# A change to a kernel

A Trainium2 kernel in Tile. Each change is traced through the code before it is run; then its result is given, and at the end why.

## The inputs

From the reference program:

~~~python
D_MODEL = 1024
BATCH = 1
SEQ = 512
DEPTH = 1
DEC_BATCH = 8
DEC_SEQ = 8
PAST_LEN = 2048
PAGE_SIZE = 128
D_CONV = D_MODEL
CONV_WIDTH = 3
HEAD_DIM = 64
N_HEADS = D_MODEL // HEAD_DIM
N_KV_HEADS = 4
GROUP = N_HEADS // N_KV_HEADS
WINDOW = 128
BLOCK = WINDOW
D_FF = 2816
Q_WIDTH = N_HEADS * HEAD_DIM
KV_WIDTH = N_KV_HEADS * HEAD_DIM
IN_WIDTH = 3 * D_CONV + Q_WIDTH + 2 * KV_WIDTH + 2 * D_MODEL
RMS_EPS = 1e-6
NEG_INF = -1e30
kernel_name = 'hybrid_conv_swa_sink_convffn_adaln_step'
_drawn_inputs = setup_inputs
def setup_inputs(seed: int = 0) -> dict:
    key = jax.random.key(seed)
    ks = jax.random.split(key, 24)
    f32 = jnp.float32
    def nrm(k, shape, scale=1.0):
        return jax.random.normal(k, shape, f32) * scale
    buf_len = min(WINDOW, PAST_LEN)
    return {
        'x_prompt': nrm(ks[0], (BATCH, SEQ, D_MODEL)),
        'x_sample': nrm(ks[1], (DEC_BATCH, DEC_SEQ, D_MODEL)),
        'c_prompt': nrm(ks[2], (BATCH, D_MODEL)),
        'c_sample': nrm(ks[3], (DEC_BATCH, D_MODEL)),
        'state_conv': nrm(ks[4], (DEPTH, DEC_BATCH, CONV_WIDTH - 1, D_CONV)),
        'cache_k_win': nrm(ks[5], (DEPTH, DEC_BATCH, buf_len, N_KV_HEADS, HEAD_DIM)),
        'cache_v_win': nrm(ks[6], (DEPTH, DEC_BATCH, buf_len, N_KV_HEADS, HEAD_DIM)),
        'state_ffn_conv': nrm(ks[7], (DEPTH, DEC_BATCH, CONV_WIDTH - 1, D_FF)),
        'norm1_g': 1.0 + nrm(ks[8], (DEPTH, D_MODEL), 0.01),
        'norm2_g': 1.0 + nrm(ks[9], (DEPTH, D_MODEL), 0.01),
        'w_ada': nrm(ks[10], (DEPTH, D_MODEL, 6 * D_MODEL), 0.3 * D_MODEL ** -0.5),
        'b_ada': nrm(ks[11], (DEPTH, 6 * D_MODEL), 0.01),
        'w_in': nrm(ks[12], (DEPTH, D_MODEL, IN_WIDTH), D_MODEL ** -0.5),
        'conv_w': nrm(ks[13], (DEPTH, CONV_WIDTH, D_CONV), CONV_WIDTH ** -0.5),
        'w_conv_out': nrm(ks[14], (DEPTH, D_CONV, D_MODEL), D_CONV ** -0.5),
        'attn_sinks': nrm(ks[15], (DEPTH, N_HEADS)),
        'w_attn_out': nrm(ks[16], (DEPTH, Q_WIDTH, D_MODEL), Q_WIDTH ** -0.5),
        'w_mix_out': nrm(ks[17], (DEPTH, D_MODEL, D_MODEL), D_MODEL ** -0.5),
        'w_up': nrm(ks[18], (DEPTH, D_MODEL, 2 * D_FF), D_MODEL ** -0.5),
        'ffn_conv_w': nrm(ks[19], (DEPTH, CONV_WIDTH, D_FF), CONV_WIDTH ** -0.5),
        'w_down': nrm(ks[20], (DEPTH, D_FF, D_MODEL), D_FF ** -0.5),
        'final_g': 1.0 + nrm(ks[21], (D_MODEL,), 0.01),
    }
def setup_inputs(seed=0):
    import zlib
    import numpy as np
    out = dict(_drawn_inputs(seed))
    spreads = {}
    factors = {'norm1_g': 11.233,
     'norm2_g': 180.612,
     'b_ada': 2.934,
     'attn_sinks': 200.0,
     'final_g': 160.653,
     'state_conv': 8.0,
     'state_ffn_conv': 5.763,
     'w_attn_out': 6.271}
    for name, (base, spread) in spreads.items():
        noise = np.random.default_rng([zlib.crc32(name.encode()), seed]).standard_normal(out[name].shape)
        drawn = base * np.exp(spread * noise) if base else spread * noise
        out[name] = __import__('jax').numpy.asarray(drawn.astype(out[name].dtype))
    for name, factor in factors.items():
        out[name] = (out[name] * factor).astype(out[name].dtype)
    return out
~~~

## The kernel

This version passes the check below. Parts that the changes do not touch are left out, as marked.

~~~python
from contextlib import ExitStack
import numpy as np
import concourse.bass as bass
import concourse.tile as tile
from concourse import mybir
from concourse._compat import with_exitstack
from concourse.masks import make_identity
F32 = mybir.dt.float32
F32R = mybir.dt.float32r
AF = mybir.ActivationFunctionType
ALU = mybir.AluOpType
AX = mybir.AxisListType
P = 128
D = 1024
NK = D // P
SEQ = 512
NB = 8
NT = SEQ + 64
GRP = [(0, 256), (256, 576)]
NKV = 4
HD = 64
FF = 2816
NF = FF // P
FCH = [(0, 8), (8, 16), (16, 22)]
# ... lines 25 to 30 stand in the diff
W_BUFS = 4
S_BUFS = 5
HT = NT // 2
NORM2 = 5, 0, 3, 1, 3
WARM = 2, 5
PAIR_LOW = {2: "sums1", 3: "al", 4: "dl", 5: "sums2", 6: "bl"}
PAIR_HIGH = {2: "ah", 3: "dh", 5: "bh", 6: "ch"}
CND, CNS, CIND, CSL, CEND = 0, 256, 768, 772, 776
# ... lines 39 to 51 left out
        at = CNS + q * 2 * P
# ... lines 53 to 61 left out
def step_kernel(ctx: ExitStack, tc: tile.TileContext, ins: dict, outs: list):
# ... lines 63 to 67 left out
    wp = ctx.enter_context(tc.tile_pool(name="wp", bufs=3))
# ... lines 69 to 76 left out
    def slot(s, dt=F32, shape=None):
        return ap_.tile(shape or [P, NT], dt, tag="a", name=nm(s))
    def mmps():
        return pm.tile([P, 1024], F32, tag="mm", name=nm("mm"))
    def aux():
        return pa.tile([P, 512], F32, tag="aux", name=nm("aux"))
    pinned = []
    class InOrder:
        def __init__(self, engine):
            self.engine = engine
        def __getattr__(self, name):
            def call(*args, **kwargs):
                done = getattr(self.engine, name)(*args, **kwargs)
                return tc.keep_in_program_order(done) if self in pinned else done
# ... lines 91 to 94 left out
    pinned += [pe, act, dve, pool]
# ... lines 96 to 100 left out
    def sv(t):
        return t[:, 512:576]
    def b8(t):
        return t.rearrange("p (b t) -> p b t", b=8)
# ... lines 105 to 109 left out
    def split_slot(src, s):
        hi, lo = slot(s + "h", F32R), slot(s + "l", F32R)
        split(hi, lo, src)
        return hi, lo
    def load_w(src, nk):
        raw = wp.tile([P, nk, P], F32, tag="raw", name=nm("raw"), bufs=W_BUFS)
        sync.dma_start(raw, src)
        return raw
    def split_w(raw):
        nk = raw.shape[1]
        hi = wp.tile([P, nk, P], F32R, tag="whi", name=nm("whi"), bufs=S_BUFS)
        lo = wp.tile([P, nk, P], F32R, tag="wlo", name=nm("wlo"), bufs=S_BUFS)
        split(hi, lo, raw)
        return (lambda k: hi[:, k, :]), (lambda k: lo[:, k, :])
    def w_split(raw):
        hi, lo = (wp.tile([P, NK, P], F32R, tag=t, name=nm(t), bufs=S_BUFS) for t in ("whi", "wlo"))
        act.activation(hi, raw, AF.Copy)
        low = lambda: dve.tensor_tensor(out=lo, in0=raw, in1=hi.bitcast(F32), op=ALU.subtract)
        return ((lambda k: hi[:, k, :]), (lambda k: lo[:, k, :])), low
    def w_split_adding(raw):
        hi, lo = (wp.tile([P, NK, P], F32R, tag=t, name=nm(t), bufs=S_BUFS) for t in ("whi", "wlo"))
        act.activation(hi, raw, AF.Copy)
        def low():
            act.activation(lo, raw, AF.Copy, scale=-1.0)
            pool.dma_start(lo, raw, accum_op=ALU.add)
        return ((lambda k: hi[:, k, :]), (lambda k: lo[:, k, :])), low
    def split_w_slots(raw):
        nk = raw.shape[1]
        parts = []
        for k0 in range(0, nk, 4):
            n = min(4, nk - k0)
            hi, lo = slot("wh", F32R, [P, n, P]), slot("wl", F32R, [P, n, P])
            split(hi, lo, raw[:, k0 : k0 + n, :])
            parts.append((hi, lo))
        return (lambda k: parts[k // 4][0][:, k % 4, :]), (lambda k: parts[k // 4][1][:, k % 4, :])
    def weights(src, nk):
        return split_w(load_w(src, nk))
    filler = []
    def fill(gen, rate):
        filler[:] = [gen, rate, 0.0]
    ticks = [0]
    def tick():
        ticks[0] += 1
        if filler:
            filler[2] += filler[1]
            while filler and filler[2] >= 1.0:
                filler[2] -= 1.0
                if next(filler[0], True):
                    filler.clear()
    def drain():
        while filler:
            if next(filler[0], True):
                filler.clear()
# ... lines 163 to 171 left out
    def product(w, xs, order=None):
        ps = mmps()
        for k in order or range(len(xs)):
            kstep(halves(ps), w, xs, k)
            tick()
        return pf(ps)
    def product_g(w, xs, g, bank=None, between=None):
        a = aux() if bank is None else bank
# ... lines 180 to 185 left out
    class PairOperands:
        def __init__(self, x, kp, made, values=None, beside=False):
            self.x, self.kp = (x[kp], x[kp + 4]), kp
            self.r = values and (values[kp], values[kp + 4])
            self.made, self.beside = made, beside
        def sums(self):
            if not self.r:
                self.r = slot("r0"), slot("r1")
                for r, (hi, lo) in zip(self.r, self.x):
                    dve.tensor_tensor(out=r, in0=hi.bitcast(F32), in1=lo.bitcast(F32), op=ALU.add)
            (r0, r1), t = self.r, slot("tw")
            self.t = t
            a, b = slice(0, HT), slice(HT, NT)
            dve.tensor_tensor(out=t[:, a], in0=r0[:, a], in1=r0[:, b], op=ALU.subtract)
            dve.tensor_tensor(out=t[:, b], in0=r1[:, b], in1=t[:, a], op=ALU.add)
            dve.tensor_tensor(out=r0[:, b], in0=r0[:, b], in1=r1[:, b], op=ALU.subtract)
            dve.tensor_tensor(out=r0[:, a], in0=r1[:, a], in1=t[:, b], op=ALU.subtract)
        def high(self):
            made, (h0, l0), (h1, l1) = self.made, *self.x
            self.th, self.tl = slot("th", F32R), slot("tl", F32R)
            act.activation(self.th, self.t, AF.Copy)
            if self.kp % 2 == 0:
                made["n4"] = slot("nh", F32R), slot("nl", F32R)
            a, b = slice(0, HT), slice(HT, NT)
            at = (a, b)[self.kp % 2]
            nh, nl = made["n4"]
            self.nh, self.nl = nh[:, at], nl[:, at]
            self.n3_parts = [y[:, b] for y in (h0, l0)]
            if self.beside:
                if self.kp % 2 == 0:
                    made["n3"] = slot("nh", F32R), slot("nl", F32R)
                self.n3_parts = [y[:, at] for y in made["n3"]]
                act.activation(self.n3_parts[0], self.r[0][:, b], AF.Copy)
            made.setdefault("op", {}).setdefault("n3", []).append(tuple(self.n3_parts))
            act.activation(self.nh, self.r[0][:, a], AF.Copy)
            for name, hi, lo, c in (
                ("x00", h0, l0, a), ("x10", h1, l1, a), ("x11", h1, l1, b),
                ("n1", self.th, self.tl, a), ("t2", self.th, self.tl, b), ("n4", nh, nl, at),
            ):
                made.setdefault("op", {}).setdefault(name, []).append((hi[:, c], lo[:, c]))
        def low(self):
            parts = [(self.tl, self.t, self.th), (self.nl, self.r[0][:, :HT], self.nh)]
            if self.beside:
                parts.append((self.n3_parts[1], self.r[0][:, HT:], self.n3_parts[0]))
            for lo, src, hi in parts:
                dve.tensor_tensor(out=lo, in0=src, in1=hi.bitcast(F32), op=ALU.subtract)
        def n3(self):
            if not self.beside:
                split(*self.n3_parts, self.r[0][:, HT:])
        def all(self):
            self.sums()
            self.high()
            self.low()
            self.n3()
    def pair_weights(ra, rb):
        c0, c1 = slice(0, 4), slice(4, 8)
        w = {}
        def add(out, x, y):
            dve.tensor_tensor(out=out, in0=x, in1=y, op=ALU.add)
        def tiles():
            return [wp.tile([P, NK, P], F32R, tag=t, name=nm(t), bufs=S_BUFS) for t in ("whi", "wlo")]
        def high(name, src, get):
            w[name] = hi, lo = get()
            act.activation(hi, src, AF.Copy)
        def low(name, src):
            hi, lo = w[name]
            dve.tensor_tensor(out=lo, in0=src, in1=hi.bitcast(F32), op=ALU.subtract)
        def s3_slots():
            return slot("wh", F32R, [P, 4, P]), slot("wl", F32R, [P, 4, P])
        def sums1():
            w["raw"] = slot("s3", shape=[P, 4, P])
            add(w["raw"], ra[:, c0], rb[:, c0])
            add(rb[:, c0], rb[:, c0], rb[:, c1])
        def sums2():
            add(ra[:, c0], ra[:, c0], rb[:, c0])
            add(ra[:, c1], ra[:, c1], ra[:, c0])
        def named(n0, n1, name):
            hi, lo = w[name]
            w[n0] = (lambda k: hi[:, k, :]), (lambda k: lo[:, k, :])
            if n1:
                w[n1] = (lambda k: hi[:, k + 4, :]), (lambda k: lo[:, k + 4, :])
        def one(name, src, get, n0, n1):
            return (lambda: (high(name, src(), get), named(n0, n1, name))), (lambda: low(name, src()))
        ah, al = one("A", lambda: ra, tiles, "a0", "a1")
        dh, dl = one("D", lambda: w["raw"], s3_slots, "s3", None)
        bh, bl = one("B", lambda: rb, tiles, "s1", "b1")
        ch, cl = one("C", lambda: ra, tiles, "s2", "s4")
        return w, dict(sums1=sums1, sums2=sums2, ah=ah, al=al, bh=bh, bl=bl, ch=ch, cl=cl, dh=dh, dl=dl)
# ... lines 274 to 281 stand in the diff
            (hi, lo), xs = w[wn], x[xn_]
            for k in range(4):
                xh, xl = xs[k]
                passes = (hi(k), xh), (hi(k), xl), (lo(k), xh)
                for n, (wt, xx) in enumerate(passes):
                    matmul(
                        bank, wt, xx, start=not more and k + n == 0, stop=k + n == 5,
                        skip_group_check=more,
                    )
                tick()
            if at in (1, 3):
                act.copy(p1 if at == 1 else p5, bank)
            elif at == 2:
                dve.tensor_tensor(out=u, in0=Y, in1=p1, op=ALU.subtract)
            elif at == 4:
                out_a0(X)
            elif at == 6:
                dve.tensor_tensor(out=v, in0=Y, in1=p1, op=ALU.subtract)
                out_b0(v, W, ALU.add)
                out_b1(v, p5, ALU.subtract)
            elif at == 7:
                out_a1(Z, u, ALU.subtract)
            if at in steps:
                steps[at]()
        if 0 in steps:
            steps[0]()
        part(1, X, "a0", "x00")
        part(2, Y, "s2", "t2")
        part(3, Z, "s1", "n1")
        part(4, X, "a1", "x10", True)
        part(5, W, "b1", "n4")
        part(6, Y, "s3", "n3", True)
        part(7, Z, "s4", "x11", True)
    def kpm(w, m0, k0=0, nk=NK):
        return w[k0 * P : (k0 + nk) * P, m0 : m0 + P].rearrange("(k p) m -> p k m", p=P)
    w_in = ins["w_in"][0]
# ... lines 318 to 322 left out
    cs = wp.tile([P, NK, P], F32, tag="raw", name="cs", bufs=W_BUFS).rearrange("p k m -> p (k m)")
    nc.vector.memset(cs[:32], 0.0)
    par = cp.tile([88, P], F32, tag="par", name="par")
    pool.dma_start(par[0:48, :], ins["b_ada"].rearrange("o (r c) -> (o r) c", c=P))
    pool.dma_start(par[48:56, :], ins["norm1_g"].rearrange("o (r c) -> (o r) c", c=P))
    pool.dma_start(par[56:64, :], ins["norm2_g"].rearrange("o (r c) -> (o r) c", c=P))
    pool.dma_start(par[64:88, :], ins["conv_w"].rearrange("o a (r c) -> (o a r) c", c=P))
    xs_tok = []
    def x_load(i):
        hv = []
        for hh in range(2):
            t = slot("x", shape=[P, 512])
            cs = slice(hh * 512, hh * 512 + 512)
            if i < 4:
                load(t, ins["x_prompt"][0, i * P : (i + 1) * P, cs])
            else:
                load(t[:64], ins["x_sample"].flatten_outer_dims()[:, cs])
            hv.append(t)
        xs_tok.append(hv)
    x_load(0)
    load(cs[0:1, :], ins["c_prompt"])
    load(cs[1:9, :], ins["c_sample"])
    aw = []
    def ada1_load(j):
        w = [[], []]
        for y in range(4):
            for x in range(2):
                c = x * D + 2 * j * P
                t = slot("ad", shape=[P, 2, 256])
                rows = ins["w_ada"][0, 2 * y * P : 2 * y * P + 2 * P, c : c + 256]
                done = load(t, rows.rearrange("(k p) m -> p k m", p=P))
                w[x].append(t)
        aw.append(w)
        return done
    def wide_load(c, x):
        raw = wp.tile([P, 4, 256], F32, tag="raw", name=nm("raw"), bufs=W_BUFS)
        rows = w_in[x * 512 : x * 512 + 512, c : c + 256]
        load(raw, rows.rearrange("(k p) m -> p k m", p=P))
        return raw
# ... lines 362 to 366 left out
    early_q = wp.tile([P, NK, P], F32, tag="raw", name=nm("raw"), bufs=W_BUFS)
    load(early_q, kpm(w_in, Q0))
    ada1_load(1)
    early.append(wide_load(K0, 1))
# ... lines 371 to 385 left out
    def rows_rsqrt(out, src, n=P):
        dve.tensor_scalar(
            out=out, in0=src, scalar1=1.0 / D, scalar2=EPS, op0=ALU.mult, op1=ALU.add
# ... lines 389 to 397 left out
    def turn_in(i, hh):
        n = P if i < 4 else 64
        a = aux()
# ... lines 401 to 410 left out
    def turn_c():
        a = aux()
# ... lines 413 to 415 left out
        a = aux()
# ... lines 417 to 426 left out
    def spread_group(r, g, rows=(64, P)):
        a = aux()
# ... lines 429 to 435 left out
    def affine(out, sc_blk, g_col, n):
        dve.scalar_tensor_tensor(
# ... lines 438 to 442 left out
            op1=ALU.mult,
# ... lines 444 to 475 left out
    def h_parts(k):
# ... lines 477 to 482 left out
        done = act.activation(sv(hi), sv(t), AF.Copy).ins
# ... lines 484 to 487 left out
        return done, dve.tensor_tensor(out=lo, in0=t, in1=hi.bitcast(F32), op=ALU.subtract).ins
    R = slot("R")
    def row_factors(g):
        c0, c1 = GRP[g]
        act.copy(R[:, c0:c1], spread_group(rs, g, (0, 64)))
    def first_step(js, k):
        xh, xl = h[k]
        parts = [(j, wk[j][n](k), xh) for j in js for n in (0, 1)]
# ... lines 496 to 539 left out
    low = early_high(1, 0)
# ... lines 541 to 584 left out
        for x, (c0, c1) in zip(kps[j], GRP):
# ... lines 586 to 588 left out
    def state_load(src, n):
        parts = []
# ... lines 591 to 597 left out
    with tc.issue_after(last_load.ins):
        raws = []
        for kk in range(2):
            raws.append(wide_load(4352, kk))
    for raw in raws:
# ... lines 603 to 609 left out
    def vt(i):
        return V[i // 2][:, i % 2, :]
    def tok_cols(t, i):
        at = i * P if i < 4 else NT - P
        return t[:, at : at + P]
    for i in range(5):
        ps = aux()
# ... lines 617 to 627 left out
    for i in (3, 4):
        a = aux()
# ... lines 630 to 637 left out
    HALF = (slice(0, 64), slice(64, 128))
# ... lines 639 to 648 left out
    def queries(t, ps=None):
        scale = HD**-0.5 if ps is None else 1.0
        if ps is None:
            ps = product(weights(kpm(w_in, Q0 + t * P), NK), h)
        low = slot("low", F32R, [P, 512])
# ... lines 654 to 657 left out
        for par in range(2):
            q, mine, other = qq[par], HALF[par], HALF[1 - par]
            nc.vector.scalar_tensor_tensor(
                out=low[mine], in0=pv(ps)[mine], scalar=scale, in1=q[mine].bitcast(F32),
                op0=ALU.mult, op1=ALU.subtract,
            )
            nc.gpsimd.dma_start(q[other].bitcast(F32), low[mine].bitcast(F32))
# ... lines 665 to 667 left out
            nc.vector.tensor_scalar(
                out=dst[mine], in0=sv(ps)[mine].rearrange("p (q b t) -> p q b t", q=2, b=4),
                scalar1=scale, scalar2=None, op0=ALU.mult,
# ... lines 671 to 679 left out
    tc.keep_in_program_order(
        nc.gpsimd.dma_start(snk, ins["attn_sinks"][0, :].partition_broadcast(P))
# ... lines 682 to 686 left out
    nc.sync.dma_start(con[:, 0:256], ins["consts"][:, CND : CND + 256])
    nd = con[:, 0:256]
    con2 = slot("con2", shape=[P, 520])
    nc.sync.dma_start(con2, ins["consts"][:, CNS:CEND])
# ... lines 691 to 694 left out
    nc.vector.tensor_scalar(out=nsnk, in0=snk, scalar1=-1.0, scalar2=None, op0=ALU.mult)
    snks = cp.tile([P, 4], F32, tag="snks", name="snks")
    sel = cp.tile([P, 4, 4], F32, tag="sel", name="sel")
    nc.vector.tensor_tensor(
# ... lines 699 to 701 left out
        op=ALU.mult,
    )
    nc.vector.reduce_sum(out=snks, in_=sel, axis=AX.X)
    nsnks = cp.tile([P, 4], F32, tag="nsnks", name="nsnks")
    nc.vector.tensor_scalar(out=nsnks, in0=snks, scalar1=-1.0, scalar2=None, op0=ALU.mult)
    par2 = cp.tile([74, P], F32, tag="par2", name="par2")
    for dst, src in (
        (par2[:66], ins["ffn_conv_w"].rearrange("o a (r c) -> (o a r) c", c=P)),
        (par2[66:], ins["final_g"].rearrange("(r c) -> r c", c=P)),
# ... lines 711 to 714 left out
    def state_in(parts, nm_, n):
        t = cp.tile([P, n, 16], F32, tag=nm_, name=nm_)
        ps = aux()
        for m in range(n):
            c = m % 4 * P
            transpose(ps[:, m * 16 : m * 16 + 16], parts[m // 4][:16, c : c + P], ident[:16, :16])
        nc.scalar.copy(t.rearrange("p m r -> p (m r)"), ps[:, : n * 16])
        return t
    pinned.append(pe)
    ot = [wp.tile([P, 4, NT], F32, tag="oh", name=nm("o"), bufs=2) for _ in range(2)]
    def softmax(s, n, sinks, nsinks, w):
        nmx = sp.tile([P, n], F32, tag="nmx", name=nm("nmx"))
        for x in range(n // 2):
            nc.vector.tensor_reduce(
                out=nmx[:, 2 * x : 2 * x + 2], in_=s[x][:, :, :w], axis=AX.X, op=ALU.max, negate=True
# ... lines 730 to 742 left out
        for x in range(n):
            nc.vector.tensor_scalar(
                out=s[x // 2][:, x % 2, :w], in0=s[x // 2][:, x % 2, :w],
                scalar1=den[:, x : x + 1], scalar2=None, op0=ALU.mult,
            )
    caches = {}
    def cache_load(q):
        caches[q] = []
        for x in (2 * q, 2 * q + 1):
            for src in ("cache_k_win", "cache_v_win"):
                t = slot("cKV", shape=[P, 2, 256])
                nc.sync.dma_start(
                    t, ins[src][0, 2 * x : 2 * x + 2].rearrange("b w h d -> w b (h d)")
                )
                caches[q].append(t)
    def decode_scores(q, s, cV):
        kTc = []
        for raw, v in (caches[q][:2], caches[q][2:]):
            cV.append(v)
            a = aux()
            for b in range(2):
                for j in range(2):
                    at = (b * 2 + j) * P
                    transpose(a[:, at : at + P], raw[:, b, j * P : j * P + P], ident)
            t = slot("kTc", shape=[P, 2, 2, P])
            nc.scalar.copy(t.rearrange("p b j w -> p (b j w)"), a)
            kTc.append(t)
            yield False
        s += [slot("s", shape=[P, 2, 256]) for _ in range(2)]
        S = [aux() for _ in range(2)]
        for j in range(2):
# ... lines 774 to 783 left out
            for hf in range(2):
                matmul(
                    S[hf][:, at + P : at + 2 * P], lhs[HALF[hf]], tok_cols(kT[j][HALF[hf]], 4),
                    start=True, stop=True,
                )
            for hf in range(2):
                hd = 2 * j + hf
                nc.vector.scalar_tensor_tensor(
# ... lines 792 to 798 stand in the diff
        pt = []
        for kt in range(2):
            a = aux()
            for hd in range(4):
                transpose(
                    a[:, hd * P : hd * P + P], s[hd // 2][:, hd % 2, kt * P : kt * P + P], ident
                )
# ... lines 806 to 824 stand in the diff
                src = src[:, 2 * j + hf]
                dst = ot[j][:, 2 * hf : 2 * hf + 2, c]
                nc.scalar.copy(
                    dst[HALF[hf]].rearrange("p g (b t) -> p g b t", b=4), src[:, hf]
                )
                nc.scalar.copy(
# ... lines 831 to 837 stand in the diff
    def prompt_scores(hd, i, ss):
        w = 256 if i else P
        k0 = (i - 1) * P if i else 0
        ss += [slot("s", shape=[P, 2, 256]) for _ in range(2)]
        kh, kl = (x[:, k0 : k0 + 256] for x in KS[hd])
        for x in range(2):
            S = aux()
            for e in range(2):
# ... lines 846 to 849 left out
            for e in range(2):
                nc.vector.scalar_tensor_tensor(
                    out=ss[x][:, e, :w], in0=nd[:, 256 - w : 256],
                    scalar=2.0 ** (-8.0 * (4 * hd + 2 * x + e + 1) / 16),
                    in1=S[:, e * 256 : e * 256 + w], op0=ALU.mult, op1=ALU.add,
                )
    def prompt_turn(hd, i, ss):
        pts = []
        for kt in range(2 if i else 1):
            a = aux()
# ... lines 860 to 865 left out
            t = slot("pt", shape=[P, 512])
            nc.scalar.copy(t, a)
            pts.append(t)
        return pts
    def prompt_values(hd, i, pts):
        nkt = len(pts)
        O = aux()
        for n in range(2 * nkt):
            kt, par = n // 2, n % 2
            done = nc.tensor.matmul(
                O[HALF[par], :256],
                vt(i - nkt + 1 + kt)[:, hd * 64 : hd * 64 + 64],
# ... lines 878 to 880 left out
            if n:
                tc.keep_in_program_order(done)
        nc.scalar.copy(
            ot[hd // 2][:, 2 * (hd % 2) : 2 * (hd % 2) + 2, i * P : i * P + P],
            O[:, :256].rearrange("p (g c) -> p g c", g=2),
        )
    def attention():
        scored = turned = None
        for n in range(18):
# ... lines 890 to 892 left out
            if arg:
                yield from prompt_ready(*arg)
# ... lines 895 to 900 left out
            yield False
            if arg:
                h4 = slice(4 * arg[0], 4 * arg[0] + 4)
                softmax(scored[2], 4, snk[:, h4], nsnk[:, h4], 256 if arg[1] else P)
            yield False
        filler[1] = 0.5
        waiting = None
        for n in range(3):
            s, more = [], []
            if n < 2:
                yield from decode_scores(n, s, more)
            if waiting is not None:
                yield from waiting
# ... lines 914 to 919 left out
    def b10(t):
        return t[:, 514:594].rearrange("p (b e) -> p b e", b=8)
    def conv(u, w0, w1, w2, st):
        nc.gpsimd.tensor_copy(out=b10(u)[:, :, 0:2], in_=st.rearrange("p (b e) -> p b e", b=8))
# ... lines 924 to 927 left out
    def conv_taps(y, u, w1, w2):
        for at, w in ((1, w1), (2, w2)):
            dve.scalar_tensor_tensor(
                out=y[:, :592], in0=u[:, at : at + 592], scalar=w, in1=y[:, :592],
                op0=ALU.mult, op1=ALU.add,
            )
    def conv_times(ps, y):
        t = slot("cy")
        dve.tensor_tensor(out=pv(t), in0=pv(ps), in1=pv(y), op=ALU.mult)
        dve.tensor_tensor(out=b8(sv(t)), in0=b8(sv(ps)), in1=b10(y)[:, :, 0:8], op=ALU.mult)
        return t
    def keep_state(u, m):
        nc.gpsimd.tensor_copy(out=sto[:, m, 0:2], in_=u[:, 512:514])
        nc.gpsimd.tensor_copy(
            out=sto[:, m, 2:18].rearrange("p (b e) -> p b e", b=8), in_=b10(u)[:, :, 8:10]
        )
    def state_out(n, dst_p, dst_s):
        for m0 in range(0, n, 4):
            c = min(4, n - m0)
            a = aux()
# ... lines 948 to 951 left out
            cs = slice(m0 * P, (m0 + c) * P)
            nc.gpsimd.dma_start(dst_p.rearrange("o b r c -> (o b r) c")[:, cs], t[0:2, : c * P])
            nc.gpsimd.dma_start(dst_s.rearrange("o b r c -> (o b r) c")[:, cs], t[2:18, : c * P])
    def side_by_side(ps, ks, cols):
        order = [(k, j) for k in reversed(ks) for j in (3, 0, 1, 2)]
        for n, (k, j) in enumerate(order):
            done = nc.tensor.matmul(
# ... lines 959 to 961 left out
            if n:
                tc.keep_in_program_order(done)
    def modulation(c0):
        ps = aux()
        cols = {}
        def rows(k):
            cols[k] = [slot("ada", shape=[P, 512]) for _ in range(4)]
            for j, t in enumerate(cols[k]):
                c = c0 + 512 * j
                sync.dma_start(t, ins["w_ada"][0, k * P : k * P + P, c : c + 512])
        rows(0)
        yield False
        rows(1)
        yield False
        for k in range(0, NK, 2):
            yield False
            side_by_side(ps, (k, k + 1), cols)
            for kk in (k + 2, k + 3):
                if kk < NK:
                    rows(kk)
            yield False
        row = slot("row", shape=[P, 512])
        nc.scalar.copy(row, ps)
        t = aux()
        yield False
        for cc in range(4):
            transpose(t[:, cc * P : cc * P + P], row[:, cc * P : cc * P + P], ident)
        b0 = c0 // P
        nc.vector.tensor_tensor(
            out=modT[:, b0 : b0 + 16, :].rearrange("p (j c) r -> p j c r", j=4),
            in0=t.rearrange("p (c j r) -> p j c r", c=4, j=4)[:, :, :, 0:9],
            in1=parT[:, b0 : b0 + 16]
            .rearrange("p (j c) -> p j c", j=4)
            .unsqueeze(3)
            .to_broadcast([P, 4, 4, 9]),
            op=ALU.add,
        )
        yield False
# ... lines 1000 to 1012 stand in the diff
            tc.keep_in_program_order(
                nc.gpsimd.dma_start(
                    dst[:, 0:120, :].rearrange("b (x w) c -> b x (w c)", x=2),
                    src[0].rearrange("b w h d -> b w (h d)")[:, 8:128, :].rearrange(
                        "b (x w) c -> b x (w c)", x=2
                    ),
                )
            )
        if 1 <= m <= 3:
# ... lines 1022 to 1028 stand in the diff
            a = aux()
            transpose(a[:, :74], par2, ident[:74, :74])
# ... lines 1031 to 1037 stand in the diff
            out=b10(u)[:, :, 2:10], in0=b8(sv(ps)), in1=b8(sv(c_sb)), op=ALU.mult
# ... lines 1039 to 1046 stand in the diff
        def a0(ps):
            act.activation(sa[:, :HT], ps, AF.Sigmoid)
        def a1(x, y, op):
            dve.tensor_tensor(out=sa[:, HT:], in0=x, in1=y, op=op)
            act.activation(sa[:, HT:], sa[:, HT:], AF.Sigmoid)
        def b0(x, y, op):
            dve.tensor_tensor(out=sb[:, :HT], in0=x, in1=y, op=op)
        def b1(x, y, op):
            dve.tensor_tensor(out=sb[:, HT:], in0=x, in1=y, op=op)
# ... lines 1056 to 1063 stand in the diff
        if n < len(gate_cols):
            raws[n] = [load_w(kpm(w_in, gate_cols[n] + c), NK) for c in (0, P)]
    def conv_out(m, w):
        ps = product(w, gcv)
# ... lines 1068 to 1090 stand in the diff
    def gated(m):
        if sg[m] is not None:
            dve.tensor_tensor(out=ya[m], in0=ya[m], in1=sg[m], op=ALU.mult)
            sg[m] = None
    for n in range(len(gate_cols)):
        if n + 1 < len(gate_cols):
            gate_raws(n + 2)
            after, steps = pair_weights(*raws[n + 1])
            steps = in_turn(steps)
            if n >= 4:
                steps[5] = lambda m=2 * n - 8: gated(m)
                steps[7] = lambda m=2 * n - 7: gated(m)
        else:
            w_next[0] = weights(kpm(wao, 0), NK)
            raw = load_w(kpm(wao, 4 * P), NK)
            steps = {
# ... lines 1107 to 1113 stand in the diff
    part_o(NK)
    gb = sg[NK:]
    pinned.append(sync)
    filler[1] = 11 / 44
    w_mix = ins["w_mix_out"][0]
    mixed, values, made_mix = [None] * NK, [None] * NK, {}
    ops, steps = [], {}
    order = [m for kp in range(4) for m in (kp, kp + 4)]
    def mixed_in(m, ps, between):
        values[m] = t = gb[m]
        dve.tensor_tensor(out=t, in0=ps, in1=t, op=ALU.mult)
        dve.tensor_tensor(out=t, in0=t, in1=ya[m], op=ALU.add)
# ... lines 1126 to 1130 left out
    def w_high(i):
        src = kpm(wao, order[i] * P) if i < NK else kpm(w_mix, 0)
        w_next[i], lows[i] = w_split(load_w(src, NK))
    lows = {}
    w_high(2)
    for i, m in enumerate(order):
        ps = product(w_next.pop(i), o)
        if i + 2 in lows:
            lows.pop(i + 2)()
        if i == 1:
            raws = [load_w(kpm(w_mix, c * P), NK) for c in (1, 2)]
            w_pair, steps = pair_weights(*raws)
            del raws
        between = [steps[n] for n in PAIR_LOW.get(i, "").split()]
        if i and i % 2 == 0:
            between.append(op.low)
# ... lines 1147 to 1151 left out
        if i % 2:
            op = PairOperands(mixed, i // 2, made_mix, values, beside=True)
            op.sums()
            op.high()
        if i == 4:
            ffn_state = state_load(ins["state_ffn_conv"], NF)
# ... lines 1158 to 1160 left out
    op.low()
    steps["cl"]()
    drain()
    def residual(ps, xt, blk, c0=0, c1=NT):
        p1 = min(c1, 512)
        dve.scalar_tensor_tensor(
            out=xt[:, c0:p1], in0=ps[:, : p1 - c0], scalar=modT[:, blk, 0:1], in1=xt[:, c0:p1],
            op0=ALU.mult, op1=ALU.add,
        )
        if c1 > 512:
            t = sp.tile([P, 64], F32, tag="rt", name=nm("rt"))
            dve.tensor_tensor(
                out=b8(t), in0=b8(ps[:, p1 - c0 :]), in1=bc(modT[:, blk, 1:9]), op=ALU.mult
            )
            dve.tensor_tensor(out=sv(xt), in0=sv(xt), in1=t, op=ALU.add)
    acc = slot("acc")
    def squares(xt, m, c0=0, c1=NT):
        if m == 0:
            act.activation(acc[:, c0:c1], xt[:, c0:c1], AF.Square)
        else:
            sq = slot("sq")
            act.activation(sq[:, c0:c1], xt[:, c0:c1], AF.Square)
            dve.tensor_tensor(
                out=acc[:, c0:c1], in0=acc[:, c0:c1], in1=sq[:, c0:c1], op=ALU.add
# ... lines 1185 to 1188 left out
    w_up, w_dn = ins["w_up"][0], ins["w_down"][0]
    def first_w():
        w, low = w_split_adding(load_w(kpm(w_up, (0, NF, 1)[len(ws)] * P), NK))
        low()
        return w
    raws = [load_w(kpm(w_mix, c * P), NK) for c in (3, 4)]
    def late_weights(m):
        late.append(split_w_slots(load_w(kpm(w_mix, m * P), NK)))
    def mix_pair(w, ma, mb, steps):
        def out(m, c0, c1):
            def done(x, y, op):
                dve.tensor_tensor(out=y, in0=x, in1=y, op=op)
                residual(y, x1[m], 16 + m, c0, c1)
            return done
        def a0(ps):
            residual(ps, x1[ma], 16 + ma, 0, HT)
        pair_product(w, made_mix["op"], steps, a0, out(ma, HT, NT), out(mb, 0, HT), out(mb, HT, NT))
    ps = product(w_next.pop(NK), mixed, order)
# ... lines 1207 to 1209 left out
    w_pair2, steps = pair_weights(*raws)
    steps = in_turn(steps)
    steps[5] = lambda: squares(x1[0], 0)
    steps[6] = lambda: late_weights(5)
    mix_pair(w_pair, 1, 2, steps)
    steps = {
        1: lambda: squares(x1[1], 1), 2: lambda: late_weights(6), 3: lambda: squares(x1[2], 2),
        4: lambda: late_weights(7), 5: lambda: ws.append(first_w()),
    }
    mix_pair(w_pair2, 3, 4, steps)
    def mix_late(m, g, between=None):
        ps = product_g(late[m - NK + 3], mixed, g, between=between)
# ... lines 1222 to 1224 left out
        if (m, g) == (NK - 3, 1):
            ws.append(first_w())
# ... lines 1227 to 1229 left out
    def norm2_rows(g):
        a = aux()
# ... lines 1232 to 1238 left out
    def norm2_scale(g, k):
        c0, c1 = GRP[g]
# ... lines 1241 to 1244 left out
        dve.scalar_tensor_tensor(
            out=t[:, c0:p1], in0=x1[k][:, c0:p1], scalar=A2[:, k, 0:1], in1=R[g][:, : p1 - c0],
            op0=ALU.mult, op1=ALU.mult,
        )
        if c1 > 512:
            s = sv(t)
            nc.gpsimd.tensor_tensor(out=b8(s), in0=b8(sv(x1[k])), in1=bc(A2[:, k, 1:9]), op=ALU.mult)
            dve.tensor_tensor(out=s, in0=s, in1=R[g][:, p1 - c0 :], op=ALU.mult)
            nc.gpsimd.tensor_tensor(
                out=b8(s), in0=b8(s), in1=bc(modT[:, 24 + k, 1:9]), op=ALU.add
            )
        return t
    def norm2_parts(g, k, t):
        c0, c1 = GRP[g]
# ... lines 1259 to 1261 left out
        act.activation(hi[:, c0:p1], t[:, c0:p1], AF.Identity, bias=B)
        dve.scalar_tensor_tensor(
            out=lo[:, c0:p1], in0=t[:, c0:p1], scalar=B, in1=hi[:, c0:p1].bitcast(F32),
            op0=ALU.add, op1=ALU.subtract,
        )
        if c1 > 512:
            split(sv(hi), sv(lo), sv(t))
# ... lines 1269 to 1273 left out
    ws.append(first_w())
# ... lines 1275 to 1321 left out
    class FfnTile:
# ... lines 1323 to 1352 left out
        def high(self):
            self.hi = slot("fh", F32R)
            act.activation(self.hi, self.t, AF.Copy)
        def low(self):
            lo = slot("fl", F32R)
            dve.tensor_tensor(out=lo, in0=self.t, in1=self.hi.bitcast(F32), op=ALU.subtract)
            fa.append((self.hi, lo))
# ... lines 1360 to 1391 left out
    def merged(*parts):
        out = {}
        for at in range(8):
            fs = [f for p in parts for f in p.get(at, [])]
            if fs:
                out[at] = lambda fs=fs: [f() for f in fs]
        return out
# ... lines 1399 to 1413 left out
    for at, (g, k) in enumerate(pend):
# ... lines 1415 to 1437 left out
    tiles = [FfnTile(m) for m in range(4)]
    ops = [PairOperands(h2, kp, made2, h2_raw) for kp in range(4)]
# ... lines 1440 to 1445 left out
    raw = [load_w(kpm(w_up, c), NK) for c in (FF + 2 * P, 3 * P)]
# ... lines 1447 to 1453 left out
    w_v2, low = w_split_adding(raw[0])
# ... lines 1455 to 1466 left out
    w_a3, low = w_split_adding(raw[1])
    low()
    raw = load_w(kpm(w_up, FF + 3 * P), NK)
# ... lines 1470 to 1479 left out
    w_v3, low = w_split_adding(raw)
    low()
    ops[3].sums()
    steps = pair.prepare()
# ... lines 1484 to 1507 left out
    n3 = [op.n3 for op in ops]
    pairs = {4: pair, 5: nxt}
    for m0, m1 in FCH:
        if m0:
            fa = []
        before = None
        for m in range(max(m0, 4), m1):
# ... lines 1515 to 1520 left out
            else:
                wd = {}
                raw = [down_load(j, m0, m1) for j in range(2)]
# ... lines 1524 to 1527 left out
            before = pair
# ... lines 1529 to 1562 left out
        def summed(m, c0=0, c1=NT, last=False):
# ... lines 1564 to 1572 left out
        def final_rows(g, sq=None):
            a = mmps()
            i0, i1, step = (0, 2, 512) if g == 0 else (2, 5, 2)
            parts = [acc3] if sq is None else [acc3, sq]
# ... lines 1577 to 1584 left out
        ps = [mmps() for _ in range(2)]
# ... lines 1586 to 1634 left out
def kernel(**inputs):
# ... lines 1636 to 1643 left out
    for name, a in arrays.items():
        args[name[3:]] = nc.dram_tensor(name, a.shape, mybir.dt.from_np(a.dtype), kind="ExternalInput").ap()
# ... lines 1646 to 1653 left out
~~~

## The check

Each version is built for the chip and then run in the instruction-level simulator with its race detector on. The run must end, and the outputs must be finite and agree with the reference within bounds. A version can fail by a data race, a semaphore race, a deadlock, NaN or inf, wrong values, a read of memory that it has not written, or a refusal by the build. The simulator fills memory that was never written with NaN and refuses most reads of bytes that still belong to an earlier tile. Tile gives a tile its slot at its first write; tiles of one tag take their slots in the order in which the code first writes them, while other ready work may be reordered; a deadlock over slots is found when the kernel is built. The race detector takes semaphore waits and drains, with what follows from them, as order. Queue order serves between TensorE's matmuls and transposes, except in the row-tile case below; on another engine it does not order a compute instruction's write after an earlier compute instruction's read, whatever the distance. It also counts as data races, when nothing orders them, two engines on one PSUM bank and 32-partition quadrant, reads included; two matmuls from different row tiles of one tiling mode into one bank and quadrant; and two Pool instructions in which different Q7 cores both read or both write the same 16 partitions, the cores being counted from each operand's start partition. A wait on an engine's compute instruction covers its earlier compute instructions. Most reads of SBUF or PSUM bytes last written under another tensor's name are refused, padding included.

## Change 1, to the kernel above

~~~diff
--- before.py
+++ after.py
@@ -25,6 +25,7 @@
 LATE = 4
 Q_TICKS = 8
 CACHE_AT = 15, 16
+ATT_RATE, ADDING_FROM, B_PAIRS = 0.215, 3, (4, 6)
 EPS = 1e-6
 NEG = -1e33
 A_BUFS = 57
@@ -274,8 +275,11 @@
     def in_turn(t):
         order = {0: "sums1 ah al", 2: "dh dl sums2", 3: "bh bl", 4: "ch cl"}
         return {at: (lambda names=names: [t[n]() for n in names.split()]) for at, names in order.items()}
-    def pair_product(w, x, steps, out_a0, out_a1, out_b0, out_b1):
-        X, Y, Z, W = (t[:, :HT] for t in (aux(), mmps(), mmps(), aux()))
+    def pair_product(w, x, steps, out_a0, out_a1, out_b0, out_b1, aside=True):
+        if aside:
+            X, Y, Z, W = (t[:, :HT] for t in (aux(), mmps(), mmps(), aux()))
+        else:
+            X, Y, W, Z = (t[:, c : c + HT] for t in (mmps(), mmps()) for c in (0, 512))
         keep, uv = slot("p15"), slot("uv")
         p1, p5, u, v = keep[:, :HT], keep[:, HT:], uv[:, :HT], uv[:, HT:]
         def part(at, bank, wn, xn_, more=False):
@@ -792,7 +796,7 @@
                     out=s[j][:, hf, :], in0=nds[:, q, :], scalar=slo[:, hd : hd + 1],
                     in1=S[hf][:, at : at + 256], op0=ALU.mult, op1=ALU.add,
                 )
-            yield False
+        yield False
         softmax(s, 4, snks, nsnks, 256)
         yield False
     def decode_values(q, s, cV):
@@ -806,19 +810,22 @@
             t = slot("pt", shape=[P, 512])
             nc.scalar.copy(t, a)
             pt.append(t)
-            yield False
+        yield False
         yield False
         c = slice(512 + 32 * q, 512 + 32 * q + 32)
+        O = aux()
+        p4 = pt[0].rearrange("p (h b r) -> p h b r", h=4, b=4)
+        o4 = O.rearrange("p (h b r) -> p h b r", h=4, b=4)
         for j in range(2):
-            O = aux()
-            matmul(O, vt(4)[:, j * P : j * P + P], pt[1], start=True, stop=False)
-            p4 = pt[0].rearrange("p (h b r) -> p h b r", h=4, b=4)
-            o4 = O.rearrange("p (h b r) -> p h b r", h=4, b=4)
+            hs = slice(2 * j, 2 * j + 2)
+            own = slice(j * 256, j * 256 + 256)
+            matmul(O[:, own], vt(4)[:, j * P : j * P + P], pt[1][:, own], start=True, stop=False)
             for b in range(4):
                 matmul(
-                    o4[:, :, b, :], cV[b // 2][:, b % 2, j * P : j * P + P], p4[:, :, b, :],
+                    o4[:, hs, b, :], cV[b // 2][:, b % 2, j * P : j * P + P], p4[:, hs, b, :],
                     start=False, stop=(b == 3),
                 )
+        for j in range(2):
             oX = slot("oX", shape=[P, 2, 32])
             for hf in range(2):
                 src = O[HALF[hf]].rearrange("p (h b x g t) -> p h x g b t", h=4, b=4, x=2, g=2)
@@ -831,7 +838,7 @@
                     oX[HALF[hf]].rearrange("p g (b t) -> p g b t", b=4), src[:, 1 - hf]
                 )
                 nc.sync.dma_start(dst[HALF[1 - hf]], oX[HALF[hf]])
-            yield False
+        yield False
     def prompt_ready(hd, i):
         while 4 * hd + 3 not in QS or ticks[0] < ready[hd]:
             yield False
@@ -1000,13 +1007,23 @@
     def modulations():
         yield from modulation(4096)
         yield True
+    def first_modulation():
+        yield from modulation(2048)
+        yield True
     def beside_conv():
         yield from attention()
-        filler[1] = 13 / 76
-        yield from modulation(2048)
         yield True
-    fill(beside_conv(), 0.19)
-    gcv = []
+    fill(beside_conv(), ATT_RATE)
+    wco, wao = ins["w_conv_out"][0], ins["w_attn_out"][0]
+    gcv, ys, made = [], {}, {}
+    ops = [PairOperands(h, kp, made) for kp in range(4)]
+    def conv_w(c0):
+        raw = load_w(kpm(w_in, c0), NK)
+        if len(gcv) + len(ys) < ADDING_FROM:
+            return split_w(raw)
+        w, low = w_split_adding(raw)
+        low()
+        return w
     for m in range(NK):
         if m in (5, 6):
             src, dst = ((ins["cache_k_win"], nks), (ins["cache_v_win"], nvs))[m - 5]
@@ -1022,7 +1039,11 @@
             key_parts(m)
             for t in (2 * m, 2 * m + 1):
                 queries(t)
-        ps = product(weights(kpm(w_in, 1024 + m * P), NK), h)
+        if m == NK - 1:
+            raws = [load_w(kpm(w_in, (B_PAIRS[0] + j) * P), NK) for j in range(2)]
+            w_pair, steps = pair_weights(*raws)
+            steps = in_turn(steps)
+        ps = product(conv_w(1024 + m * P), h)
         if m == 0:
             stT = state_in(st_conv, "stT", NK)
         if m == 1:
@@ -1031,7 +1052,10 @@
             nc.scalar.copy(par2T, a[:, :74])
         c_sb = slot("c")
         nc.scalar.copy(c_sb, ps)
-        ps = product(weights(kpm(w_in, 2048 + m * P), NK), h)
+        if m >= NK - 4:
+            ops[m - NK + 4].sums()
+            ops[m - NK + 4].high()
+        ps = product(conv_w(2048 + m * P), h)
         u = padded()
         nc.vector.tensor_tensor(out=u[:, 2:514], in0=pv(ps), in1=pv(c_sb), op=ALU.mult)
         nc.vector.tensor_tensor(
@@ -1039,8 +1063,61 @@
         )
         keep_state(u, m)
         y = conv(u, parT[:, 64 + m : 65 + m], parT[:, 72 + m : 73 + m], parT[:, 80 + m : 81 + m], stT[:, m, :])
-        ps = product(weights(kpm(w_in, m * P), NK), h)
-        gcv.append(split_slot(conv_times(ps, y), "g"))
+        if m >= NK - 4:
+            ops[m - NK + 4].low()
+        if m == NK - 1:
+            for n in sorted(steps):
+                steps[n]()
+        if m < B_PAIRS[0]:
+            ps = product(conv_w(m * P), h)
+            gcv.append(split_slot(conv_times(ps, y), "g"))
+        else:
+            ys[m] = y
+    drain()
+    pinned += [act, dve]
+    def merged(*parts):
+        out = {}
+        for at in range(8):
+            fs = [p[at] for p in parts if at in p]
+            if fs:
+                out[at] = lambda fs=fs: [f() for f in fs]
+        return out
+    def b_pair(m, w, steps):
+        ya, yb, n = ys.pop(m), ys.pop(m + 1), 512 - HT
+        ta, tb = slot("cy"), slot("cy")
+        def a0(ps):
+            dve.tensor_tensor(out=ta[:, :HT], in0=ps, in1=ya[:, :HT], op=ALU.mult)
+        def b0(x, y, op):
+            dve.tensor_tensor(out=tb[:, :HT], in0=x, in1=y, op=op)
+            dve.tensor_tensor(out=tb[:, :HT], in0=tb[:, :HT], in1=yb[:, :HT], op=ALU.mult)
+        def later(t, yy):
+            def done(x, y, op):
+                dve.tensor_tensor(out=y, in0=x, in1=y, op=op)
+                dve.tensor_tensor(out=t[:, HT:512], in0=y[:, :n], in1=yy[:, HT:512], op=ALU.mult)
+                nc.gpsimd.tensor_tensor(
+                    out=b8(sv(t)), in0=b8(y[:, n:]), in1=b10(yy)[:, :, 0:8], op=ALU.mult
+                )
+            return done
+        pair_product(w, made["op"], steps, a0, later(ta, ya), b0, later(tb, yb), aside=False)
+        return ta, tb
+    before, w_next = [], {}
+    def g_split():
+        for t in before:
+            gcv.append(split_slot(t, "g"))
+        before.clear()
+    for m in B_PAIRS:
+        parts = [{0: lambda: [op.n3() for op in ops]}] if m == B_PAIRS[0] else [{4: g_split}]
+        if m != B_PAIRS[-1]:
+            raws = [load_w(kpm(w_in, (m + 2 + j) * P), NK) for j in range(2)]
+            after, t = pair_weights(*raws)
+            parts.append(in_turn(t))
+        else:
+            raw = [load_w(kpm(wco, j * P), NK) for j in range(2)]
+            parts.append({n: lambda j=j: w_next.update({j: split_w(raw[j])}) for j, n in ((0, 2), (1, 3))})
+        done = b_pair(m, w_pair, merged(*parts))
+        before += done
+        w_pair = after if m != B_PAIRS[-1] else None
+    g_split()
     state_out(NK, ncv_p[:], ncv_s[:])
     def sigmoid_pair(w, steps):
         sa, sb = slot("sg"), slot("sg")
@@ -1056,8 +1133,7 @@
             act.activation(sb, sb, AF.Sigmoid)
         pair_product(w, made["op"], steps, a0, a1, b0, b1)
         return [sa, sb]
-    ya, made = [], {}
-    wco, wao = ins["w_conv_out"][0], ins["w_attn_out"][0]
+    ya = []
     gate_cols = [c + m * P for c in (4608, 5632) for m in range(0, NK, 2)]
     raws = {}
     def gate_raws(n):
@@ -1068,23 +1144,18 @@
         t = slot("ya")
         act.copy(t, ps)
         ya.append(t)
-    for m in range(NK - 1):
-        w = weights(kpm(wco, m * P), NK)
-        if m >= 3:
-            PairOperands(h, m - 3, made).all()
-        conv_out(m, w)
-    w_last = weights(kpm(wco, (NK - 1) * P), NK)
     gate_raws(0)
-    pinned += [pe, act, dve]
     w, steps = pair_weights(*raws[0])
     steps = in_turn(steps)
-    for n in sorted(steps):
-        steps[n]()
-    gate_raws(1)
-    conv_out(NK - 1, w_last)
-    drain()
+    for m in range(NK):
+        conv_out(m, w_next.pop(m))
+        if m + 2 < NK:
+            w_next[m + 2] = weights(kpm(wco, (m + 2) * P), NK)
+        if m == 3:
+            gate_raws(1)
+        if m >= 3 and steps:
+            steps.pop(min(steps))()
     sg, o = [], []
-    w_next = {}
     def part_o(n):
         for k in range(len(o), n):
             o.append(split_slot(ot[k // 4][:, k % 4, :], "o"))
@@ -1107,7 +1178,10 @@
                 0: lambda: gated(6), 1: lambda: gated(7), 3: lambda: part_o(2), 4: lambda: part_o(3),
                 5: lambda: w_next.update({1: split_w(raw)}), 6: lambda: part_o(5), 7: lambda: part_o(7),
             }
+        if n == 0:
+            fill(first_modulation(), 13 / 120)
         if n + 1 == len(gate_cols):
+            drain()
             fill(modulations(), 2 / 28)
         sg += sigmoid_pair(w, steps)
         w = after
~~~

### Trace

1. Hunks in order.
 - New constants `ATT_RATE, ADDING_FROM, B_PAIRS = 0.215, 3, (4, 6)`.
 - `pair_product` gains `aside`; when False, X, Y, W, Z are the bank halves of two `mmps()` tiles.
 - `decode_scores` and `decode_values` yield less often; `decode_values` puts both j groups in one `aux()` bank O.
 - `modulation(2048)` leaves `beside_conv` for `first_modulation`, filled at gate n == 0.
 - `conv_w` uses `split_w` for its first three calls, then `w_split_adding`.
 - The four `PairOperands` of h are made during conv m = 4..7 (tag "a"); `n3` is delayed.
 - B columns 4..7 become two `b_pair` calls; `drain()` and `pinned += [act, dve]` move ahead of them.
 - The `conv_out` loop holds `w_next` two ahead, with `gate_raws(0)` before it, `gate_raws(1)` at m == 3, and one gate step per trip from m = 3 (tags "raw", "whi", "wlo").
 - `fill(first_modulation(), 13 / 120)` at n == 0, and `drain()` before `modulations()`.

2. O in `decode_values`. For j = 0 the columns are 0:256, for j = 1 they are 256:512, all 128 partitions. Does the second `start=True` destroy the first group? The Trainium skill's PSUM page says `first_mm` clears the written-bits of the whole bank but not the data. By then j = 0 has taken its last addition, in TensorE order (`pinned.append(pe)`). Reads use `src[:, 2 * j + hf]`, that is heads 2j and 2j+1, inside `own`. Values are kept.

3. `aside=False`. The generator gives t0[0:288], t0[512:800], t1[0:288], t1[512:800] to X, Y, W, Z. A [P,1024] fp32 tile spans two banks, so each operand has its own bank. DVE inputs: `v = Y - p1`, `out_b0(v, W)` and `out_a1(Z, u)` each have one PSUM input. That is legal.

4. `later` in `b_pair`. y is p5 or u, both in the SBUF slots `keep` and `uv`; n = 512 - 288 = 224, and `y[:, 224:]` is 64 columns for `b8`. The Pool multiply therefore touches no PSUM. `b10(yy)[:, :, 0:8]` matches `conv_times`. Closed by `keep, uv = slot("p15"), slot("uv")`.

5. Does delayed `n3` spoil h for a plain product? It runs in step 0 of the first `b_pair`, after the last `product(conv_w(2048 + m * P), h)` at m = 7; queries ended at m = 3. Its result is first read at part 6 ("n3"). The order is right.

6. Tag "a" around the gates. h 16, th/tl 8, nh/nl 4 and ya 8 make 36. At n = 3 after part 2: sg 6, keep and uv 2, current wh/wl 2, next raw/wh/wl 3, ada 8, in all 57 against `A_BUFS = 57`. Whether some other slot is live is in lines left out. If one were, the ada slots are freed by `side_by_side` on PE, whose inputs do not depend on the waiting split. That would be a stall, not a cycle.

7. Tag "raw" through the B pairs. `load_w` sets `bufs=W_BUFS`, which is 4. At m = 7: two raws for the pair plus two `conv_w` raws, 4 in all. All steps run before the pair begins, so the next two loads find slots. The last pair loads two `wco` raws, split at steps 2 and 3. No trouble here.

8. Tag "raw" in the new `conv_out` loop. `gate_raws(0)` writes two tiles, called ra and rb, before the loop. Trips:
 - m = 0: `weights` loads raw 2, split at once. Live for the future: ra, rb.
 - m = 1, 2: raws 3 and 4 pass through the remaining two slots likewise.
 - m = 3: raw 5 is loaded and split; then `gate_raws(1)` writes two more tiles, c and d; then step 0, "sums1 ah al".
 - m = 4: `conv_out(4, ...)`, then `w_next[6] = weights(...)`, needing a fifth raw tile. Step 2 comes only after it in the code.

9. Which of the four tiles can be released before raw 6 is written? ra is still written by `sums2` (m = 4, after the load) and read by `ch`/`cl` (m = 6). rb is read by `sums2` at m = 4 and by `bh`/`bl` at m = 5. c and d are read only from gate n = 0 on, by `pair_weights(*raws[n + 1])`. Four slots, four tiles with later readers.

10. Could the scheduler run `bh`/`bl` ahead to free rb? `pinned += [act, dve]` keeps `act.activation(hi, src, AF.Copy)` and the DVE subtraction of "B" in program order. The body of `split` is left out, so its engines are not certain. A second chain does not need them: `split_w` writes raw 6 into "whi" and "wlo" tiles, and "B" takes its tiles from the same tags through `tiles()`. Tiles of one tag are first written in code order, so B's first write follows that of w6. B's write therefore waits for split 6, split 6 for raw 6, raw 6 for a release of rb (or of ra, later still), and rb for B. The chain closes on itself.

11. Is another release possible? c and d are released only within gate 0, after C, whose "whi" tile is also later than w6's. `raws[0]` stays live through the closures, and release in any case follows the last accessor. The count of 4 fits the later gate loop exactly: `gate_raws(n + 2)` with `raws[n + 1]` makes 2 + 2 and no plain weight beside them. The removed code loaded `w_last` before `gate_raws(0)` and ran every step before `gate_raws(1)`, so it never asked for a fifth.

12. Remaining places. "whi"/"wlo" stay at 4 live or fewer in the loop (w6, w7, A, B at m = 5), against `S_BUFS = 5`. The later redefinition of `merged` comes after its use here. `w_next` is made before its first use. `first_modulation` ends after 120 ticks, within gate n = 4, before `drain()`.

13. Weighing. Numerics, PSUM placement and new operands hold on the printed lines. The raw-slot cycle at m = 4 does not depend on timing: four buffers, four tiles all needed after the load of w6. It would be met when the build allocates slots. The forecast is a deadlock over the "raw" tag.

Verdict before the run: it deadlocks (chance of passing: 4 in 100).

### Result

The version deadlocked.

~~~text
DeadlockException: Deadlock detected!
Tile raw651_4325 (needed by I-4326, InstDMACopy from kernel.py::90) is waiting for a slot of tag 'raw' of pool 'wp' (bufs=4); all of that tag's slots are held by raw622_4031, raw623_4033, raw644_4263, raw645_4265.
If the tiles on a line above must be live at the same time, raise bufs= for their tag or give some of them another tag.
  line 1724, in kernel: with _tile.TileContext(nc, **_TC) as tc:
~~~

## Trying a fix

Steps 8 to 10 found it: at m = 4, `raw651_4325` is the raw tile of w6; `raw622_4031` and `raw623_4033` are ra and rb, `raw644_4263` and `raw645_4265` are c and d. `gate_raws(1)` must follow the last plain load, w7's at m = 5.

~~~diff
--- before.py
+++ after.py
@@ -1152,5 +1152,5 @@
         if m + 2 < NK:
             w_next[m + 2] = weights(kpm(wco, (m + 2) * P), NK)
-        if m == 3:
+        if m == NK - 3:
             gate_raws(1)
         if m >= 3 and steps:
~~~

While w6 and w7 load, only ra and rb are held, so two raw slots serve them. At m = 5, c and d need just one of those slots vacated by w7's split, which precedes B. `gate_raws(2)` then waits only for step 4's completion at m = 6. The "whi" and "wlo" order is unchanged. The remaining risk is a hidden later fault: tag "a" reaches 57 of 57 in gate n = 3, with other holders possibly unprinted. Chance of passing: 76 in 100.

The patched version passed the check.

The run confirms the cure: no fifth raw tile is needed. It does not test `gate_raws(1)` on a chip, where the patched version was not run. The second pair's loads are now written two trips later, at m = 5 in place of m = 3. "Must follow" holds only with `W_BUFS` and the step order kept. "waits only for step 4's completion" is too narrow: rb goes free with step 3, ra with step 4. The tag "a" doubt rested on left-out lines.

## Why change 1 failed

Two rules decide. Tiles of one tag are first written in the order in which the code writes them, as the check states, and a slot is free only after its tile's last accessor. The last accessors of all four holders were held behind the waiting load, through the order of the "whi" and "wlo" tiles. Before the change, every step of the first pair was written before `gate_raws(1)`, and `w_last` was loaded before `gate_raws(0)`, so no plain load stood beside two pairs.

On a chip. The build stops while the instructions are being ordered, so no program exists and nothing reaches a chip.

The trace in hindsight. The forecast before the run was right. Steps 8 to 10 decided it, and the message's four holders match their count.

Step 1 is false: "uses `split_w` for its first three calls". The test is `len(gcv) + len(ys) < ADDING_FROM`, and `gcv` grows once per m after three calls, so m = 0, 1, 2 give nine `split_w` calls.

Step 6 rested on left-out lines for other live slots of tag "a", and step 10 on the unseen body of `split` for its first chain; its second chain avoids that. The patched version's pass settles that nothing else in the change fails this check.

To carry over. When a change adds or moves loads of a tag, count at each load the tiles of that tag whose last use, a read or a write, comes after it in the code. If they already fill `bufs` and all those uses are held behind that load, the build deadlocks.
